# A change to a kernel

A Trainium2 kernel in Tile. Each change is traced through the code before it is run; then its result is given, and at the end why.

## The inputs

From the reference program:

~~~python
D_MODEL = 1024
BATCH = 1
SEQ = 512
DEPTH = 1
CONV_DIM = D_MODEL
CONV_KERNEL = 31
SSM_EXPAND = 2
SSM_DIM = SSM_EXPAND * D_MODEL
SSM_HEAD_DIM = 64
SSM_HEADS = SSM_DIM // SSM_HEAD_DIM
SSM_GROUPS = 4
SSM_STATE = 128
SSM_CONV = 4
SSM_CHUNK = 128
SSM_BC = 2 * SSM_GROUPS * SSM_STATE
FFN_DIM = 2816
FFN_CONV = 3
DN_ALPHA = (2 * DEPTH) ** 0.25
DN_BETA = (8 * DEPTH) ** -0.25
LN_EPS = 1e-5
RMS_EPS = 1e-5
IN_SIZES = (2 * CONV_DIM, SSM_DIM, SSM_DIM + SSM_BC, SSM_HEADS, D_MODEL, D_MODEL)
IN_DIM = sum(IN_SIZES)
DEPTH_2 = 2
N_META = 16
MIX_WIDTH = D_MODEL
ATTN_WIDTH = MIX_WIDTH // 2
CONV_WIDTH = MIX_WIDTH - ATTN_WIDTH
HEAD_DIM = 64
N_Q_HEADS = ATTN_WIDTH // HEAD_DIM
N_KV_HEADS = 2
GROUP = N_Q_HEADS // N_KV_HEADS
KV_WIDTH = N_KV_HEADS * HEAD_DIM
CONV_GROUPS = 8
CONV_K = 3
WINDOW = 128
BLOCK = 128
LEAD_PAD = BLOCK - N_META
ROPE_THETA = 500000.0
ROT_DIM = HEAD_DIM // 4
D_FF = 4 * D_MODEL
IN_WIDTH = ATTN_WIDTH + 2 * KV_WIDTH + 3 * CONV_WIDTH
def setup_inputs(seed=0):
    out = dict(first_inputs(seed))
    for name, value in second_inputs(seed + 1).items():
        if name != "x":
            out[name + "_2"] = value
    return out
def setup_inputs(seed=0):
    import zlib
    import numpy as np
    out = dict(_drawn_inputs(seed))
    spreads = {}
    factors = {'conv_dw_b': 4.177,
     'conv_ln_g': 3.74,
     'conv_ln_b': 7.72,
     'ssm_conv_b': 6.191,
     'ssm_d': 6.994,
     'ssm_norm_w': 3.715,
     'ffn_dw_b': 6.411,
     'sinks_2': 8.0}
    for name, (base, spread) in spreads.items():
        noise = np.random.default_rng([zlib.crc32(name.encode()), seed]).standard_normal(out[name].shape)
        drawn = base * np.exp(spread * noise) if base else spread * noise
        out[name] = __import__('jax').numpy.asarray(drawn.astype(out[name].dtype))
    for name, factor in factors.items():
        out[name] = (out[name] * factor).astype(out[name].dtype)
    return out
~~~

## The kernel

This version passes the check below. Parts that the changes do not touch are left out, as marked.

~~~python
from contextlib import ExitStack
import numpy as np
import concourse.bass as bass
import concourse.tile as tile
from concourse import mybir
from concourse._compat import with_exitstack
F32 = mybir.dt.float32
F32R = mybir.dt.float32r
BF16 = mybir.dt.bfloat16
I32 = mybir.dt.int32
AF = mybir.ActivationFunctionType
ALU = mybir.AluOpType
AX = mybir.AxisListType
PSUM = bass.MemoryType.PSUM
ALPHA = float(2.0 ** 0.25)
SHUF = list(range(8, 16)) + list(range(0, 8)) + list(range(16, 32))
VEC = [
    ("ln_in_g", 0, 8), ("ln_in_b", 0, 8), ("conv_dw_w", 0, 248), ("conv_dw_b", 0, 8),
    ("conv_ln_g", 0, 8), ("conv_ln_b", 0, 8), ("ssm_conv_w", 0, 96), ("ssm_conv_b", 0, 24),
    ("ssm_norm_w", 0, 16), ("ssm_d", 0, 16), ("ssm_dt_bias", 0, 1), ("ssm_a_log", 0, 1),
    ("ln1_g", 0, 8), ("ln1_b", 0, 8), ("ffn_dw_w", 0, 132), ("ffn_dw_b", 0, 44),
    ("ln2_g", 0, 8), ("ln2_b", 0, 8),
# ... lines 23 to 27 left out
VOFF = {}
NV = 0
# ... lines 30 to 32 left out
C_ID, C_ONE = 0, 128
C_COS, C_SIN = 256, 256 + 528
NC32 = 256 + 2 * 528
B_ID, B_SSD, B_ATT, B_SEL = 0, 128, 256, 512
# ... lines 37 to 39 left out
SEGX = [(16, 256, 128, 2), (272, 256, 128, 2)]
CH = 16
NBLK = 8 * 72 + 64 + 128 + 64 + 8 * 44 + 22 * 12 + 2 * (8 * 18 + 64 + 8 * 32 + 32 * 8 + 16 * 4)
NCHUNK = (NBLK + CH - 1) // CH
class Weights:
    def __init__(self, g, src, order):
        self.g, self.src, self.order = g, src, order
        self.raw, self.units, self.held = {}, {}, set()
        self.loaded = self.done = 0
    def hold(self, skip, n):
        u = (len(self.order) + 7) // 8 + skip
        assert u >= self.done, (u, self.done)
        self.held |= set(range(u, u + n))
    def load(self, parts):
        g, c = self.g, self.loaded
        self.loaded += 1
        r = self.raw[c] = g.wraw.tile([128, 2, 8, 128], F32, tag="raw", name="raw")
        src = self.src[c].rearrange("p (u k m) -> p u k m", u=2, k=8)
        n = 2 // parts
        for i in range(0, 2, n):
            g.dma(g.nc.sync, r[:, i:i + n], src[:, i:i + n])
            yield
    def _ahead(self, unit):
# ... lines 63 to 66 left out
        while self.done < min(2 * self.loaded, unit + (HAH if self.done in self.held else AHEAD)):
# ... lines 68 to 71 left out
            else:
                hi = g.whi.tile([128, 8, 128], F32R, tag="whi", name="whi")
                lo = g.wlo.tile([128, 8, 128], F32R, tag="wlo", name="wlo")
# ... lines 75 to 79 left out
    def take(self, desc):
        n = len(self.order)
        assert n < NBLK
        if n % 8 == 0:
            with self.g.tc.high_priority(offset=PRIO if n else P0):
                self._ahead(n // 8)
            self.units.pop(n // 8 - 1, None)
        self.order.append(desc)
        hi, lo = self.units[n // 8]
        return hi[:, n % 8], lo[:, n % 8]
# ... lines 90 to 92 left out
def block_kernel(ctx, tc, xin, meta, wst, wdt, vec, c32, c16, out, order):
# ... lines 94 to 96 left out
    pool = lambda n, b, **k: ctx.enter_context(tc.tile_pool(name=n, bufs=b, **k))
    const = pool("const", 1)
    g.wraw, g.whi, g.wlo = pool("wraw", 2), pool("whi", NW), pool("wlo", NW)
    pa, sm = pool("pa", NA), pool("sm", 6)
# ... lines 101 to 103 left out
    def A(name, dt=F32R):
        return new(pa, [128, 2, 528], dt, "A", name)
    def F(name, dt=F32):
        tag = FTAG.get(name, "Fe")
        return new(pfs[tag], [128, 528], dt, tag, name)
    turn = {"side": True, "pm": 0, "px": 0}
    def PM(name="pm"):
        turn["pm"] += 1
        z = not turn["side"] and turn["pm"] % 3 == 0
        return new(pz if z else pm, [128, 512], F32, "pz" if z else "pm", name)
    def PX(name="px"):
        turn["px"] += 1
        z = turn["side"] and turn["px"] % 2 == 0
        return new(pz if z else px, [128, 512], F32, "pz" if z else "px", name)
    def S(shape, name, dt=F32):
        return sm.tile(shape, dt, tag=name, name=name)
    DEP = mybir.DependencyInfo(mybir.DependencyClass.NoSync, mybir.DependencyReason.DATA)
    tags, taken, last_in = {}, set(), {}
    def new(pool_, shape, dt, tag, name):
        t = pool_.tile(shape, dt, tag=tag, name=name)
        tags[t.tensor.name] = tag
        return t
    def first(r, o):
        n = o.tensor.name
        if n in tags and n not in taken:
            taken.add(n)
            tag = tags[n]
            if tag in last_in:
                tc.add_manual_dep(r.ins, last_in[tag], DEP, reason="slot order")
            last_in[tag] = r.ins.name
        return r
    def tt(o, a, b, op):
        return first(nc.vector.tensor_tensor(o, a, b, op=op), o)
    def stt(o, a, c, b, op0, op1):
        return first(nc.vector.scalar_tensor_tensor(o, a, c, b, op0=op0, op1=op1), o)
    def ts(o, a, c, d, **k):
        return first(nc.vector.tensor_scalar(o, a, c, d, **k), o)
    def act(o, a, f, **k):
        return first(nc.scalar.activation(o, a, f, **k), o)
    def acopy(o, a):
        return first(nc.scalar.copy(o, a), o)
    def mmul(o, a, b, start, stop):
        r = first(nc.tensor.matmul(o, a, b, start=start, stop=stop), o)
        return r
    def transpose(o, a, i):
        return first(nc.tensor.transpose(o, a, i), o)
    def dma(q, o, a):
        return first(q.dma_start(o, a), o)
    def memset(o, v):
        return first(nc.vector.memset(o, v), o)
    g.dma = dma
    g.tt, g.act_copy, g.A = tt, acopy, A
    tasks = []
    def start(gen, every=0):
        t = [gen, every, every / 2]
        if every:
            tasks.append(t)
        else:
            finish(t)
        return t
    def finish(t):
        for _ in t[0]:
            pass
        if t in tasks:
            tasks.remove(t)
    def tick():
        for t in list(tasks):
            t[2] += 1
            while t[2] >= t[1]:
                t[2] -= t[1]
                if next(t[0], tasks) is tasks:
                    tasks.remove(t)
                    break
    cc = const.tile([128, C_COS], F32, tag="cc", name="cc")
    cb16 = const.tile([128, NC16], BF16, tag="cb16", name="cb16")
    vv = const.tile([128, NV], F32, tag="vv", name="vv")
    xr = []
    with tc.high_priority(offset=100000):
# ... lines 182 to 192 left out
    ident, ones = (cc[:, o:o + 128] for o in (C_ID, C_ONE))
# ... lines 194 to 197 left out
    def V(name, i=0, l=0):
        o = VOFF[name, l] + i
        return vv[:, o:o + 1]
    mhalf = const.tile([128, 4], F32, tag="mhalf", name="mhalf")
    nc.vector.memset(mhalf, -0.5)
    def rsqrt(v, p, n):
        y = S([128, 4], "rs_y")[:p, :n]
        nc.gpsimd.tensor_tensor(y, v, mhalf[:p, :n], op=ALU.pow)
        return y
    def colsum(acc, tk, nt):
        ps = PX("pcs")
        with tc.high_priority(offset=-LATE):
            for j in range(nt):
                mmul(ps[:tk, j:j + 1], acc[:, j * tk:(j + 1) * tk], ones[:, 0:1], start=True,
                     stop=True)
        return ps[:tk, :nt]
    def meansq(acc, tk, nt, width, eps):
        ps = colsum(acc, tk, nt)
        v = S([128, 4], "msv")[:tk, :nt]
        if isinstance(eps, float):
            ts(v, ps, 1.0 / width, eps, op0=ALU.mult, op1=ALU.add)
        else:
            stt(v, ps, 1.0 / width, eps, op0=ALU.mult, op1=ALU.add)
        return v
    def rstd_bcast(acc, tk, nt, width, eps):
        v = meansq(acc, tk, nt, width, eps)
        r = rsqrt(v, tk, nt)
        ps = PX("pbc")
        with tc.high_priority(offset=-LATE2):
            for j in range(nt):
                mmul(ps[:, j * tk:(j + 1) * tk], r[:, j:j + 1].to_broadcast([tk, 128]),
                     ident[:tk, :tk], start=True, stop=True)
        return ps[:, 0:nt * tk]
    def split(dst, src):
        acopy(dst[0], src)
        tt(dst[1], src, dst[0].bitcast(F32), op=ALU.subtract)
    def gemm(acts, name, segs, mt, kt0=0):
        pss = [PM() for _ in segs]
        n = len(acts)
        for k in range(n):
            hi, lo = ws.take((name, kt0 + k, mt))
            for p, (c0, cn) in zip(pss, segs):
                mmul(p[:, :cn], hi, acts[k][:, 0, c0:c0 + cn], start=(k == 0), stop=False)
                mmul(p[:, :cn], hi, acts[k][:, 1, c0:c0 + cn], start=False, stop=False)
            for p, (c0, cn) in zip(pss, segs):
                mmul(p[:, :cn], lo, acts[k][:, 0, c0:c0 + cn], start=False, stop=(k == n - 1))
            tick()
        return [p[:, :cn] for p, (c0, cn) in zip(pss, segs)]
    def gemm_ko(acts, name, ms):
        pss = [PM() for _ in ms]
        for k, x in enumerate(acts):
            for m, p in zip(ms, pss):
                hi, lo = ws.take((name, k, m))
                mmul(p, hi, x[:, 0, 0:512], start=(k == 0), stop=False)
                mmul(p, hi, x[:, 1, 0:512], start=False, stop=False)
                mmul(p, lo, x[:, 0, 0:512], start=False, stop=(k == len(acts) - 1))
        return pss
    def gemm_ab(acts, name, ms, segs, evac, then=None, kt0=0, first=None, again=False, bank=False,
                ko=False):
        n = len(acts)
        blk, pss = {}, {}
        def part(m, si, ks):
            c0, cn = segs[si][:2]
            if bank:
                if m not in pss:
                    pss[m] = PM()
                p = pss[m][:, si * cn:(si + 1) * cn]
            else:
                if (m, si) not in pss:
                    pss[m, si] = PM()
                p = pss[m, si][:, :cn]
            for k in ks:
                if (m, k) not in blk or again:
                    blk[m, k] = ws.take((name, kt0 + k, m))
                hi, lo = blk[m, k]
                mmul(p, hi, acts[k][:, 0, c0:c0 + cn], start=(k == 0), stop=False)
                mmul(p, hi, acts[k][:, 1, c0:c0 + cn], start=False, stop=False)
                mmul(p, lo, acts[k][:, 0, c0:c0 + cn], start=False, stop=(k == n - 1))
                tick()
            if ks[-1] == n - 1:
                evac(m, si, pss[m] if bank else p)
        k0 = {}
        if first is not None:
            for m in ms[:first[0]]:
                part(m, 0, range(first[1]))
                k0[m] = first[1]
            first[2]()
        for si in range(2):
            if ko:
                for k in range(n):
                    for m in ms:
                        part(m, si, [k])
            else:
                for m in ms:
                    part(m, si, range(0 if si else k0.get(m, 0), n))
            if si == 0 and then is not None:
                then()
    class Sum:
        def __init__(self, cn, late=0):
            self.late = late
            self.t, self.cn, self.n, self.prev = F("sum")[:, :cn], cn, 0, None
        def square(self, x):
            self.flush()
            if self.n == 0:
                act(self.t, x, AF.Square)
            else:
                self.prev = F("sq")[:, :self.cn]
                act(self.prev, x, AF.Square)
            self.n += 1
        def flush(self):
            if self.prev is not None:
                with tc.high_priority(offset=-self.late):
                    tt(self.t, self.t, self.prev, op=ALU.add)
                self.prev = None
            return self.t
    ALL = [(0, 512)]
    def layer_norm(tiles, seg, cb, acc=None):
        c0, cn, tk, nt = seg
        sl = slice(c0, c0 + cn)
        if acc is None:
            acc = F("lnacc")[:, :cn]
            tt(acc, tiles[0][:, sl], tiles[1][:, sl], op=ALU.add)
            for i in range(2, 8):
                tt(acc, acc, tiles[i][:, sl], op=ALU.add)
                yield
        mu = PX("pmu")[:, :cn]
        mmul(mu, ones, acc, start=True, stop=True)
        sq = Sum(cn)
        for i in range(8):
            x = tiles[i][:, sl]
            stt(x, mu, -1.0 / 1024, x, op0=ALU.mult, op1=ALU.add)
            sq.square(x)
            yield
        sq.flush()
        r = rstd_bcast(sq.t, tk, nt, 1024, 1e-5)
        for i in range(8):
            x = tiles[i][:, sl]
# ... lines 335 to 337 left out
    def run(gen):
        for _ in gen:
            pass
# ... lines 341 to 347 left out
    for q in range(4):
        with tc.high_priority(offset=STP * (5 - q)):
            for j in range(2):
                nc.vector.bn_stats(st[:, q, j, :], xr[q][:, j * 512:(j + 1) * 512])
            nc.vector.bn_aggr(mv[:, q, :], st[:, q].rearrange("p a b -> p (a b)"))
            o = slice(q, q + 1)
            ts(lv[:, o], mv[:, q, 1:2], 1e-5, None, op0=ALU.add)
            tc.keep_in_program_order(nc.gpsimd.tensor_tensor(lr[:, o], lv[:, o], mhalf[:, 0:1], op=ALU.pow))
            if q < 3:
                nc.gpsimd.tensor_tensor(nm[:, o], mv[:, q, 0:1], lr[:, o], op=ALU.mult)
                nc.gpsimd.tensor_tensor(nm[:, o], zero4[:, o], nm[:, o], op=ALU.subtract)
                act(xr[q], xr[q], AF.Identity, scale=lr[:, o], bias=nm[:, o])
            else:
                x0, x1 = (xr[q][:, j * 512:(j + 1) * 512] for j in range(2))
# ... lines 362 to 364 left out
    for f in range(9):
        if f < 8:
            ps = PX("ptr")
            for q in range(4):
                transpose(ps[:, q * 128:(q + 1) * 128], xr[q][:, f * 128:(f + 1) * 128], ident)
            t = F("xt")[:, 0:512]
            act(t, ps, AF.Identity, scale=V("ln_in_g", f), bias=V("ln_in_b", f))
            xts.append(t)
        if f:
            h_ = hA[f - 1]
            if f % 2:
                first(nc.vector.tensor_copy(h_[:, 0, 0:512], xts[f - 1]), h_)
            else:
                acopy(h_[:, 0, 0:512], xts[f - 1])
            tt(h_[:, 1, 0:512], xts[f - 1], h_[:, 0, 0:512].bitcast(F32), op=ALU.subtract)
    for name, n in (("conv_dw_w", 248), ("conv_ln_g", 8), ("conv_ln_b", 8), ("ssm_conv_w", 96),
                    ("ssm_conv_b", 24), ("ffn_dw_w", 66), ("ffn_dw_b", 22)):
        o = VOFF[name, 0]
        ts(vv[:, o:o + n], vv[:, o:o + n], 0.5, None, op0=ALU.mult)
    vts, cts = {}, {}
    def conv31(i):
        v = vts[i]
        if i % 2 == 0:
            cts["t"] = A(f"c{i}", F32)
        c = cts[i] = cts["t"][:, i % 2, 0:512]
        act(c, v, AF.Identity, scale=V("conv_dw_w", i * 31 + 30), bias=V("conv_dw_b", i))
        with tc.high_priority(offset=-CONV):
            for j in range(29, -1, -1):
                s = 30 - j
                stt(c[:, s:], v[:, :512 - s], V("conv_dw_w", i * 31 + j), c[:, s:],
                    op0=ALU.mult, op1=ALU.add)
    def glu(i):
# ... lines 397 to 403 left out
        v = vts["t"][:, i % 2, 0:512]
        act(v, pg_, AF.Tanh, scale=0.5)
        stt(v, v, 1.0, pa_, op0=ALU.add, op1=ALU.mult)
        vts[i] = v
        conv31(i)
    DT = {}
    def time_steps():
        raw = A("wdt", F32).rearrange("p a b -> p (a b)")[:, 0:1024]
        dma(nc.scalar, raw, wdt)
        wh, wl = (A(f"wdt{j}").rearrange("p a b -> p (a b)")[:, 0:1024] for j in range(2))
        split((wh, wl), raw)
        ps = PM("pdt")
        for k in range(8):
            sl = slice(k * 128, (k + 1) * 128)
            mmul(ps, wh[:, sl], hA[k][:, 0, 0:512], start=(k == 0), stop=False)
            mmul(ps, wh[:, sl], hA[k][:, 1, 0:512], start=False, stop=False)
            mmul(ps, wl[:, sl], hA[k][:, 0, 0:512], start=False, stop=(k == 7))
        yield
        w = lambda name: F(name)[:, 0:128]
        x, e, u, s = w("dtx"), w("dte"), w("dtu"), w("dts")
        for c in range(4):
            q = slice(32 * c, 32 * c + 32)
            act(x[q], ps[q, c * 128:(c + 1) * 128], AF.Identity, bias=V("ssm_dt_bias")[q])
        stt(e, x, -1.0, x, op0=ALU.mult, op1=ALU.max)
        act(e, e, AF.Exp, scale=-1.0)
        ts(u, e, 2.0, None, op0=ALU.add)
        nc.vector.reciprocal(u, u)
        tt(s, e, u, op=ALU.mult)
        tt(e, s, s, op=ALU.mult)
        ts(u, e, 1.0 / 17, 1.0 / 15, op0=ALU.mult, op1=ALU.add)
        for n in (13, 11, 9, 7, 5, 3, 1):
            tt(u, u, e, op=ALU.mult)
            ts(u, u, 1.0 / n, None, op0=ALU.add)
        tt(u, u, s, op=ALU.mult)
        ts(x, x, 0.0, None, op0=ALU.max)
        stt(x, u, 2.0, x, op0=ALU.mult, op1=ALU.add)
        ah = S([128, 1], "ahead")
        act(ah, V("ssm_a_log"), AF.Exp)
# ... lines 442 to 445 left out
        tok = const.tile([128, 4, 4, 32], F32, tag="tok", name="tok")
        dtT, nacs, dtds, cd = (tok[:, i] for i in range(4))
        pt = PX("pdt2")
        transpose(pt[:, 0:128], x, ident)
        transpose(pt[:, 128:256], u, ident)
        pv = pt[:, 0:256].rearrange("p (i c h) -> p i c h", i=2, c=4)
        first(nc.vector.tensor_copy(dtT, pv[:, 0]), dtT)
        ts(nacs, pv[:, 1], -1.0, None, op0=ALU.mult)
        ahl = F("ahl", BF16)[:, 0:512]
        b16 = F("dtb", BF16)[:, 0:128]
# ... lines 456 to 462 left out
        yield
        pl = PX("plast")
        mmul(pl[:, 0:128], ident[:, 127:128].to_broadcast([128, 128]), nacs.rearrange("p c h -> p (c h)"), start=True, stop=True)
        plv = pl[:, 0:128].rearrange("p (c h) -> p c h", c=4)
        act(cd, plv, AF.Exp, scale=-1.0)
        tt(dtds, nacs, plv, op=ALU.subtract)
        act(dtds, dtds, AF.Exp)
        tt(dtds, dtT, dtds, op=ALU.mult)
        DT["t"] = ahl, dtT, nacs, dtds, cd
    XG, YN = {}, {}
    def xbc_tile(m, dst):
        ps, = gemm(hA, "w_in", ALL, 32 + m)
        act(dst, ps, AF.Identity, scale=V("ssm_conv_w", m * 4 + 3), bias=V("ssm_conv_b", m))
        for j in (2, 1, 0):
            s = 3 - j
            stt(dst[:, s:], ps[:, :512 - s], V("ssm_conv_w", m * 4 + j), dst[:, s:],
                op0=ALU.mult, op1=ALU.add)
        th = F("th")[:, 0:512]
        act(th, dst, AF.Tanh)
        stt(dst, th, 1.0, dst, op0=ALU.add, op1=ALU.mult)
    def ssd_in(gr):
        bc = A(f"bc{gr}", F32)
        xbc_tile(16 + gr, bc[:, 0, 0:512])
        xbc_tile(20 + gr, bc[:, 1, 0:512])
        xs = [A(f"x{gr}_{j}", F32) for j in range(2)]
        for j in range(4):
            xbc_tile(4 * gr + j, xs[j // 2][:, j % 2, 0:512])
        XG[gr] = (bc, xs)
    def ssd_core(gr):
        ahl, dtT, nacs, dtds, cd = DT["t"]
        bc, xs_ = XG[gr]
        bT, cT = bc[:, 0, 0:512], bc[:, 1, 0:512]
        pcb = PX("pcb")
        for c in range(4):
            sl = slice(c * 128, (c + 1) * 128)
            mmul(pcb[:, sl], bT[:, sl], cT[:, sl], start=True, stop=True)
        cbs = F("cbs")[:, 0:512]
        acopy(cbs, pcb)
        pbt = PX("pbt")
        for c in range(3):
            transpose(pbt[:, c * 128:(c + 1) * 128], bT[:, c * 128:(c + 1) * 128], ident)
        btok = F("btok")[:, 0:384]
        acopy(btok, pbt[:, 0:384])
        pend = []
        def flush():
            while pend:
                pend.pop(0)()
        for hf in range(2):
            X = xs_[hf]
# ... lines 512 to 516 left out
            for cp in range(2):
                pt = PX("ptx")
                for c in range(2):
                    for t in range(2):
                        cs = (2 * cp + c) * 128
                        transpose(pt[:, (2 * c + t) * 128:(2 * c + t + 1) * 128],
                                            X[:, t, cs:cs + 128], ident)
                pv = pt.rearrange("p (c h q) -> p c h q", c=2, h=4)
                bb = lambda a, n: a[:, 2 * cp:2 * cp + n, h0:h0 + 4, None].to_broadcast([128, n, 4, 64])
                tt(v4(xt[:, 2 * cp:2 * cp + 2]), pv, bb(dtT, 2), op=ALU.mult)
                n = 2 if cp == 0 else 1
                tt(v4(xd[:, 2 * cp:2 * cp + n]), pv[:, 0:n], bb(dtds, n), op=ALU.mult)
            yield
            for c in range(3):
                ps = PX("pst")[:, 0:256]
                mmul(ps, btok[:, c * 128:(c + 1) * 128], xd[:, c, :], start=True, stop=True)
                if c == 0:
                    acopy(pr[:, 0, :], ps)
                else:
                    pq = pr[:, c, :].rearrange("p (h q) -> p h q", h=4)
                    tt(pq, pr[:, c - 1, :].rearrange("p (h q) -> p h q", h=4),
                       cd[:, c, h0:h0 + 4, None].to_broadcast([128, 4, 64]), op=ALU.mult)
                    tt(pr[:, c, :], pr[:, c, :], ps, op=ALU.add)
            yield
            for t in range(2):
                h = h0 + 2 * t
                flush()
                pE = PX("pE")[:, 0:384]
                for r in range(2):
                    mmul(pE[64 * r:64 * r + 64], sel[:, h + r:h + r + 1].to_broadcast([128, 64]),
                         ahl[:, 128:512], start=True, stop=True)
                e = F("e")[:, 0:384]
                act(e, pE, AF.Exp)
                po = PX("po")[:, 0:384]
                for c in range(3):
                    mmul(po[:, c * 128:(c + 1) * 128], pr[:, c, 128 * t:128 * t + 128],
                         cT[:, (c + 1) * 128:(c + 2) * 128], start=True, stop=True)
                tt(e, e, po, op=ALU.mult)
                x_ = X[:, t, 0:512]
                d = V("ssm_d", 4 * gr + 2 * hf + t)
                stt(x_[:, 128:512], x_[:, 128:512], d, e, op0=ALU.mult, op1=ALU.add)
                act(x_[:, 0:128], x_[:, 0:128], AF.Copy, scale=d)
                decs = []
                for r in range(2):
                    pA = PX("pA")
                    mmul(pA, sel[:, h + r:h + r + 1].to_broadcast([128, 128]), ahl, start=True,
                         stop=False)
                    mmul(pA, identb, mask_ssd, start=False, stop=True)
                    dec = F("dec")[:, 0:512]
                    for c in range(4):
                        sl = slice(c * 128, (c + 1) * 128)
                        act(dec[:, sl], pA[:, sl], AF.Exp, bias=nacs[:, c, h + r:h + r + 1])
                    tt(dec, dec, cbs, op=ALU.mult)
                    decs.append(dec)
                    if r == 0:
                        yield
                def products(t=t, decs=decs, xt=xt, x_=x_):
                    py = PX("py")
                    for c in range(4):
                        sl = slice(c * 128, (c + 1) * 128)
                        for r in range(2):
                            hc = 64 * (2 * t + r)
                            mmul(py[64 * r:64 * r + 64, sl], xt[:, c, hc:hc + 64], decs[r][:, sl],
                                 start=True, stop=True)
                    tt(x_, x_, py, op=ALU.add)
                pend.append(products)
                yield
        flush()
    def ssd_gate(gr):
        _, xs_ = XG.pop(gr)
        acc = F("zacc")[:, 0:512]
        for j in range(4):
            ps, = gemm(hA, "w_in", ALL, 16 + 4 * gr + j)
            y = xs_[j // 2][:, j % 2, 0:512]
            th = F("zth")[:, 0:512]
            act(th, ps, AF.Tanh, scale=0.5)
            stt(th, th, 1.0, ps, op0=ALU.add, op1=ALU.mult)
            stt(y, th, 0.5, y, op0=ALU.mult, op1=ALU.mult)
            if j == 0:
                act(acc, y, AF.Square)
# ... lines 597 to 601 left out
    def ssd_norm(gr, acc, xs_):
        r = rstd_bcast(acc, 128, 4, 512, 1e-5)
        for j in range(4):
            y = xs_[j // 2][:, j % 2, 0:512]
            stt(y, y, V("ssm_norm_w", 4 * gr + j), r, op0=ALU.mult, op1=ALU.mult)
            yn = A(f"yn{gr}_{j}")
            split((yn[:, 0, 0:512], yn[:, 1, 0:512]), y)
            YN[4 * gr + j] = yn
            yield
    CN = {}
    def conv_norm():
        def cb(i):
            x = cts[i]
            w = F("cw")[:, 0:512]
            act(w, x, AF.Identity, scale=V("conv_ln_g", i), bias=V("conv_ln_b", i))
            act(x, x, AF.Tanh, scale=V("conv_ln_g", i), bias=V("conv_ln_b", i))
            stt(x, x, 1.0, w, op0=ALU.add, op1=ALU.mult)
            CN[i] = A(f"cn{i}")
            split((CN[i][:, 0, 0:512], CN[i][:, 1, 0:512]), x)
            del cts[i]
        yield from layer_norm([cts[i] for i in range(8)], (0, 512, 128, 4), cb)
    gate = {}
    def gate_tile(which, m):
        pg, = gemm(hA, "w_in", ALL, 56 + 8 * which + m)
        if which == 1:
            t = F("gb")[:, 0:512]
        else:
            if m % 2 == 0:
                gate["t"] = A(f"ga{m}", F32)
            t = gate["t"][:, m % 2, 0:512]
        act(t, pg, AF.Tanh, scale=0.5)
        gate[which, m] = t
    part = {}
    def ssm_out(half, m):
        ps, = gemm([YN[8 * half + k] for k in range(8)], "w_ssm_out", ALL, m, kt0=8 * half)
        if half == 0:
            if m % 2 == 0:
                part["t"] = A(f"part{m}", F32)
            part[m] = part["t"][:, m % 2, 0:512]
            acopy(part[m], ps)
        else:
            t = gate.pop((1, m))
            tt(part[m], part[m], ps, op=ALU.add)
            stt(part[m], t, 1.0, part[m], op0=ALU.add, op1=ALU.mult)
    mix = []
    def conv_out(m):
        ps, = gemm([CN[k] for k in range(8)], "w_conv_out", ALL, m)
        t = gate.pop((0, m))
        stt(t, t, 1.0, ps, op0=ALU.add, op1=ALU.mult)
        tt(t, t, part[m], op=ALU.add)
        x = A(f"mix{m}")
        act(x[:, 0, 0:512], t, AF.Copy, scale=0.5)
        stt(x[:, 1, 0:512], t, 0.5, x[:, 0, 0:512].bitcast(F32), op0=ALU.mult, op1=ALU.subtract)
        mix.append(x)
    for i in range(8):
        glu(i)
        if i == DTI:
            start(time_steps(), EV['dt'])
    ssd_in(0)
    t = start(ssd_core(0), EV['core0'])
    ssd_in(1)
    finish(t)
    n0 = ssd_gate(0)
    t = start(ssd_core(1), EV['core1'])
    ssd_in(2)
    finish(t)
    n = ssd_gate(1)
    t = start(ssd_core(2), EV['core2'])
    gate_tile(0, 0)
    gate_tile(0, 1)
    finish(n0)
    finish(n)
    for m in range(8):
        ssm_out(0, m)
    finish(t)
    n0 = ssd_gate(2)
    ssd_in(3)
    t = start(ssd_core(3), EV['core3'])
    for m in range(2, 8):
        gate_tile(0, m)
    finish(t)
    n = ssd_gate(3)
    gate_tile(1, 0)
    gate_tile(1, 1)
    finish(n0)
    finish(n)
    turn["side"] = False
    t = start(conv_norm(), EV['cn'])
    for m in range(8):
        if m < 6:
            gate_tile(1, m + 2)
        ssm_out(1, m)
    finish(t)
    ws.hold(8, 6)
    for m in range(8):
        conv_out(m)
    RS = {}
    def residual(m, si, ps):
        if m % 2 == 0 and si == 0:
            RS["t"] = A(f"r{m}", F32)
        if si == 0:
            RS[m] = RS["t"][:, m % 2, :]
        c0, cn = SEG512[si][:2]
        r = RS[m][:, 16 + c0:16 + c0 + cn]
        s = hA[m].bitcast(F32)
        stt(r, s[:, 0, c0:c0 + cn], ALPHA, ps, op0=ALU.mult, op1=ALU.add)
        stt(r, s[:, 1, c0:c0 + cn], ALPHA, r, op0=ALU.mult, op1=ALU.add)
        if m == 0:
            RS["acc", si] = F("racc")[:, 0:256]
        elif m == 1:
            tt(RS["acc", si], RS[0][:, 16 + c0:16 + c0 + cn], r, op=ALU.add)
        else:
            tt(RS["acc", si], RS["acc", si], r, op=ALU.add)
    def x_seg(si):
        c0, cn, tk, nt = SEG512[si]
        return 16 + c0, cn, tk, nt
    def ln1(si):
        c0, cn, _, _ = SEG512[si]
        def cb(i):
            x = RS[i][:, 16 + c0:16 + c0 + cn]
            hi, lo = hA[i][:, 0, c0:c0 + cn], hA[i][:, 1, c0:c0 + cn]
            act(hi, x, AF.Identity, scale=V("ln1_g", i), bias=V("ln1_b", i))
            ts(x, x, V("ln1_g", i), V("ln1_b", i), op0=ALU.mult, op1=ALU.add)
            tt(lo, x, hi.bitcast(F32), op=ALU.subtract)
        yield from layer_norm([RS[i] for i in range(8)], x_seg(si), cb, RS["acc", si])
    ws.hold(8, 6)
    pend = []
    gemm_ab(mix, "w_o", range(8), SEG512, residual, lambda: pend.append(start(ln1(0), EV['ln1'])))
    pend.append(start(ln1(1)))
    def conv3(dst, ps, m):
        act(dst, ps, AF.Identity, scale=V("ffn_dw_w", m * 3 + 2), bias=V("ffn_dw_b", m))
        for j in (1, 0):
            s = 2 - j
            stt(dst[:, s:], ps[:, :512 - s], V("ffn_dw_w", m * 3 + j), dst[:, s:],
                op0=ALU.mult, op1=ALU.add)
    ff, cgs = [], {}
    def up_evac(m, si, ps):
        if si == 0:
            return
        if m < 22:
            cg = cgs[m] = F("cg")[:, 0:512]
            conv3(cg, ps, m)
            th = F("fth")[:, 0:512]
            act(th, cg, AF.Tanh)
            stt(cg, th, 1.0, cg, op0=ALU.add, op1=ALU.mult)
        else:
            cv = F("cv")[:, 0:512]
# ... lines 749 to 751 left out
            split((f[:, 0, 16:528], f[:, 1, 16:528]), cv)
            ff.append(f)
    ms = [m for i in range(22) for m in (i, 22 + i)]
    finish(pend.pop(0))
    gemm_ab(hA, "w_ffn_up", ms[:FU], SEG512, up_evac, lambda: finish(pend.pop(0)), bank=True, ko=KF)
    for m in ms[FU:]:
        ps, = gemm(hA, "w_ffn_up", ALL, m)
        up_evac(m, 1, ps)
    def pre_tile(i, nxt, sl, sq):
        gain, l, dst = nxt["gain"], nxt["layer"], nxt["acts"]
        x, hi, lo = h[i][:, sl], dst[i][:, 0, sl], dst[i][:, 1, sl]
        act(hi, x, AF.Copy, scale=V(gain, i, l))
        stt(lo, x, V(gain, i, l), hi.bitcast(F32), op0=ALU.mult, op1=ALU.subtract)
        sq.square(x)
    def pre_scale(sq, si, seg, nxt):
        c0, cn, tk, nt = seg
        sq.flush()
        yield
        if nxt["square"]:
            v = meansq(sq.t, tk, nt, 1024, 1e-6)
            nxt["eps", si] = S([128, 4], "eps")[:tk, :nt]
            stt(nxt["eps", si], v, 1e-6, v, op0=ALU.mult, op1=ALU.mult)
        else:
            acopy(nxt["rb"][:, c0:c0 + cn], rstd_bcast(sq.t, tk, nt, 1024, 1e-6))
    def ln2(si):
        c0, cn, tk, nt = x_seg(si)
        seg = SEG528[si]
        sl = slice(seg[0], seg[0] + seg[1])
        sq = Sum(264, SUML)
        def cb(i):
            act(h[i][:, c0:c0 + cn], h[i][:, c0:c0 + cn], AF.Identity, scale=V("ln2_g", i),
                bias=V("ln2_b", i))
            if si == 0:
                dma(nc.sync, h[i][:, 0:16], meta[:, i * 16:(i + 1) * 16])
            pre_tile(i, pre, sl, sq)
        yield from layer_norm(h, (c0, cn, tk, nt), cb, RS["acc", si])
        scales.append(start(pre_scale(sq, si, seg, pre), EV['ps']))
    def post_pre(fs, sums, segs, si, gain, l, nxt, eps):
        c0, cn, tk, nt = segs[si]
        sl = slice(c0, c0 + cn)
        sums[si].flush()
        r = rstd_bcast(sums[si].t, tk, nt, 1024, eps(si))
        sq = Sum(cn, SUML)
        for i in range(8):
            f = fs[i][:, sl]
            stt(f, f, V(gain, i, l), r, op0=ALU.mult, op1=ALU.mult)
            tt(h[i][:, sl], h[i][:, sl], f, op=ALU.add)
            if nxt is None:
                dma(nc.sync if i % 2 else nc.scalar, out[i, :, c0 - 16:c0 - 16 + cn], h[i][:, sl])
            else:
                pre_tile(i, nxt, sl, sq)
            yield
        if nxt is not None:
            scales.append(start(pre_scale(sq, si, segs[si], nxt), EV['ps']))
    def normed(ys, gain, l, seg, dst):
        c0, cn, tk, nt = seg
        sl = slice(c0, c0 + cn)
        sq = Sum(cn)
        for i in range(4):
            sq.square(ys[i][:, sl])
        sq.flush()
        r = rstd_bcast(sq.t, tk, nt, 512, 1e-6)
        for i in range(4):
            y = ys[i][:, sl]
            stt(y, y, V(gain, i, l), r, op0=ALU.mult, op1=ALU.mult)
            split((dst[i][:, 0, sl], dst[i][:, 1, sl]), y)
            if i % 2:
                yield
    def attention(l, Q, K, vt, vm, yP, norm, norms):
        def unit(b, pr):
            if b == 0:
                q0, nq, k0, nk, j0 = 0, 16, 0, 16, 128
            elif b == 1:
                q0, nq, k0, nk, j0 = 16, 128, 0, 144, 112
            else:
                q0, nq, k0, nk, j0 = 16 + 128 * (b - 1), 128, 16 + 128 * (b - 2), 256, 0
            sc = [PX("psc")[:nq, 0:2 * nk].rearrange("p (i k) -> p i k", i=2) for _ in range(2)]
            for i in range(2):
                for j, (a, kk) in enumerate(((0, 0), (1, 0), (0, 1))):
                    for r in range(2):
                        ro = slice(64 * r, 64 * r + 64)
                        mmul(sc[r][:, i, :], Q[2 * pr + i][ro, a, q0:q0 + nq],
                             K[ro, kk, k0:k0 + nk], start=(j == 0), stop=(j == 2))
            ex = []
            for r in range(2):
                so = VOFF["sinks", l] + 4 * pr + 2 * r
                sk = vv[:nq, so:so + 2]
                st = S([128, 6, 2], "att")
                m, nm, es, sm_, den = (st[:nq, j, :] for j in range(5))
                p = F("p")[:nq, 0:2 * nk].rearrange("p (i k) -> p i k", i=2)
                for i in range(2):
                    first(nc.vector.tensor_tensor_reduce(
                        p[:, i, :], sc[r][:, i, :], mask_att[:nq, j0:j0 + nk], 0.125,
                        sk[:, i:i + 1], op0=ALU.add, op1=ALU.max, accum_out=m[:, i:i + 1]), p)
                ts(nm, m, -1.0, None, op0=ALU.mult)
                tt(es, sk, m, op=ALU.subtract)
                for i in range(2):
                    act(p[:, i, :], p[:, i, :], AF.Exp, bias=nm[:, i:i + 1],
                        accum_out=sm_[:, i:i + 1])
                act(es, es, AF.Exp)
                ex.append((p, es, sm_, den))
            yield
            if b < 2:
# ... lines 855 to 858 left out
            for p, es, sm_, den in ex:
                tt(den, sm_, es, op=ALU.add)
                nc.vector.reciprocal(den, den)
                for i in range(2):
                    ts(p[:, i, :], p[:, i, :], den[:, i:i + 1], None, op0=ALU.mult)
                pt = PX("ppt")
                pT = F("pT")[:, 0:512]
                for j, (o, n, _) in enumerate(kbs):
                    for i in range(2):
                        c = (2 * j + i) * 128
                        transpose(pt[:n, c:c + nq], p[:, i, o:o + n], ident[:nq, :nq])
                v3 = lambda t, j, n: t[:n, 256 * j:256 * j + 256].rearrange("p (i q) -> p i q", i=2)[:, :, :nq]
                if b < 2:
                    for j, (o, n, _) in enumerate(kbs):
                        acopy(v3(pT, j, n), v3(pt, j, n))
                else:
                    acopy(pT, pt)
                pTs.append(pT)
            yield
            po = PX("po")
            for i in range(2):
                for j, (o, n, v) in enumerate(kbs):
                    for r in range(2):
                        mmul(po[64 * r:64 * r + 64, 128 * i:128 * i + nq], v[:n, 64 * r:64 * r + 64],
                             pTs[r][:n, (2 * j + i) * 128:(2 * j + i) * 128 + nq],
                             start=(j == 0), stop=(j == len(kbs) - 1))
# ... lines 885 to 887 left out
        live = []
        for n in range(len(units) + LAG + LAG2):
            if n >= LAG + LAG2:
                run(live[n - LAG - LAG2])
            if n < len(units):
                live.append(unit(*units[n]))
                next(live[n])
            if LAG <= n < len(units) + LAG:
                next(live[n - LAG])
            if n >= LAG + LAG2 and units[n - LAG - LAG2] == (2, 1):
                norms.append(start(norm(0), EV['an']))
            yield
        norms.append(start(norm(1)))
    def operand(gain, layer, square, acts):
        return {"gain": gain, "layer": layer, "square": square, "acts": acts[:8],
                "rb": None if square else F("rb")}
    h, scales = [], []
    pre = operand("mix_pre_g", 0, False, ff)
    for m in range(4):
        ps, = gemm(ff, "w_ffn_down", [(16, 512)], m)
        for si in range(2):
            residual(m, si, ps[:, 256 * si:256 * si + 256])
    def begin_ln2():
        h.extend(RS[i] for i in range(8))
        pend.append(start(ln2(0), EV['ln2']))
    ws.hold(22, WI)
    gemm_ab(ff, "w_ffn_down", range(4, 8), SEGX, residual, begin_ln2, again=True)
    pend.append(start(ln2(1)))
    S528 = [(0, 264), (264, 264)]
    for l in range(2):
        psegs = SEG528 if l == 0 else SEGX
        gsegs = [(c0, cn) for (c0, cn, _, _) in psegs]
        one = S528 if l == 0 else [(16, 512)]
        w_in, w_out, w_up, w_down = (f"{n}{l}" for n in ("w_in_2_", "w_out_2_", "w_up_2_", "w_down_2_"))
        trig = A("trig", F32)
        dma(nc.sync, trig.rearrange("p a b -> p (a b)"), c32[:, C_COS:C_COS + 1056])
        cos, sin = trig[:, 0, :], trig[:, 1, :]
        acts, rb = pre["acts"], pre["rb"]
        qkv, qkv_pair = {}, {}
        def qkv_tile(m):
            if m // 2 not in qkv_pair:
                qkv_pair[m // 2] = A("qkv", F32)
            return qkv_pair[m // 2][:, m % 2, :]
        def proj(dst, p, c0, cn):
            tt(dst[:, c0:c0 + cn], p, rb[:, c0:c0 + cn], op=ALU.mult)
        def rope(x, sl):
            sw = F("rsw")
            first(nc.vector.stream_shuffle(sw[:, sl], x[:, sl], SHUF), sw)
            tt(x[:, sl], x[:, sl], cos[:, sl], op=ALU.mult)
            tt(sw[:, sl], sw[:, sl], sin[:, sl], op=ALU.mult)
            tt(x[:, sl], x[:, sl], sw[:, sl], op=ALU.add)
        KV = {}
        def qkv_done(m):
            x = qkv.pop(m)
            if m == 4:
                rope(x, slice(0, 528))
                K = KV["k"] = A("k")
                split((K[:, 0, :], K[:, 1, :]), x)
            elif m == 5:
                vt = F("vt")[:, 0:512].rearrange("p (b d) -> p b d", b=4)
                vm = const.tile([16, 128], F32, tag="vm", name="vm")
                KV["v"] = vt, vm
                pt = PX("pvt")
                for b in range(4):
                    transpose(pt[:, b * 128:(b + 1) * 128], x[:, 16 + b * 128:144 + b * 128], ident)
                acopy(vt.rearrange("p b d -> p (b d)"), pt)
                pt = PX("pvm")
                transpose(pt[:16, 0:128], x[:, 0:16], ident)
                acopy(vm, pt[:16, 0:128])
            else:
                sl = slice(0 if l == 0 else 16, 528)
                rope(x, sl)
                q = A(f"q{m}")
# ... lines 961 to 963 left out
        def qkv_evac(m, si, ps):
            wait.append((m, si, ps))
            if m == 4:
                return
# ... lines 968 to 986 left out
        norms = []
        turn["side"] = True
        att = start(attention(l, [KV[i] for i in range(4)], KV["k"], *KV["v"], yP,
                              lambda si: normed(ya, "attn_out_g", l, psegs[si], yn[0:4]), norms), EV['att'])
        cP = [A(f"yc{i}", F32) for i in range(2)]
        yc = [cP[i // 2][:, i % 2, :] for i in range(4)]
        sl = slice(one[0][0], 528)
        ws.hold(12, WO)
        for j in range(4):
# ... lines 996 to 1000 left out
            y = yc[j]
            act(y, u, AF.Copy, scale=V("conv_w", j * 3 + 2, l))
            for k in (1, 0):
                s = 2 - k
                stt(y[:, s:], u[:, :528 - s], V("conv_w", j * 3 + k, l), y[:, s:],
                    op0=ALU.mult, op1=ALU.add)
            bg = F("cbg")
# ... lines 1008 to 1015 left out
        o = [oP[i // 2][:, i % 2, :] for i in range(8)]
        sums = [Sum(psegs[si][1]) for si in range(2)]
        def out_evac(m, si, ps):
            c0, cn = gsegs[si]
            acopy(o[m][:, c0:c0 + cn], ps)
            sums[si].square(ps)
        pre = operand("mlp_pre_g", l, True, yn)
        ws.hold(8, UP)
        post = lambda si: pend.append(start(post_pre(o, sums, psegs, si, "mix_post_g", l, pre, lambda si: 1e-6),
                                            EV['post'] * (1 - si)))
        gemm_ab(yn, w_out, range(8), gsegs, out_evac, lambda: post(0),
                first=(FO, 4, lambda: [run(normed(yc, "conv_out_g", l, psegs[si], yn[4:8]))
                                     for si in range(2)]))
        post(1)
        mlp = pre
        acts = mlp["acts"]
        fP = [A(f"f{i}", F32) for i in range(4)]
        f = [fP[i // 2][:, i % 2, :] for i in range(8)]
        fsums = None
        for half in range(2):
            r2 = {}
            def up_evac2(m, si, ps, sg=gsegs):
                c0, cn = sg[si]
                if m not in r2:
                    r2[m] = A(f"r2_{m}")
                x = r2[m]
                t = F("relu")[:, :cn]
                act(t, ps, AF.Relu)
                act(x[:, 0, c0:c0 + cn], t, AF.Square)
                tt(t, t, t, op=ALU.mult)
                tt(x[:, 1, c0:c0 + cn], t, x[:, 0, c0:c0 + cn].bitcast(F32), op=ALU.subtract)
            ms = list(range(16 * half, 16 * half + 16))
            if half == 0:
                finish(pend.pop(0))
                gemm_ab(acts, w_up, ms[:UP], gsegs, up_evac2, lambda: finish(pend.pop(0)), ko=KO)
            for m in (ms[UP:] if half == 0 else ms):
                for si, p in enumerate(gemm(acts, w_up, one, m)):
                    up_evac2(m, si, p, one)
            ra = [r2[m] for m in ms]
            def down_evac(m, si, ps, sg=gsegs):
                c0, cn = sg[si]
                fm = f[m][:, c0:c0 + cn]
                if half == 0:
                    acopy(fm, ps)
                else:
                    tt(fm, fm, ps, op=ALU.add)
                    fsums[si].square(fm)
            while scales:
                finish(scales.pop(0))
            if half == 1:
                fsums = [Sum(psegs[si][1]) for si in range(2)]
            sg = gsegs if half else one
            for m in range(4 if half else 8):
                for si, p in enumerate(gemm(ra, w_down, sg, m, kt0=16 * half)):
                    down_evac(m, si, p, sg)
        pre = operand("mix_pre_g", 1, False, ra) if l == 0 else None
        if l == 0:
            ws.hold(16, WI)
        post = lambda si: pend.append(start(post_pre(f, fsums, psegs, si, "mlp_post_g", l, pre,
                                                     lambda si: mlp["eps", si]),
                                            EV['post2'] * (1 - si)))
        gemm_ab(ra, w_down, range(4, 8), gsegs, down_evac, lambda: post(0), kt0=16, again=True)
        post(1)
    while pend:
        finish(pend.pop(0))
    assert len(order) == NBLK, (len(order), NBLK)
WI, UP, WO, FO, FU = 5, 4, 6, 6, 6
KO, KF, KI = 1, 0, 0
PRIO, P0, STP, CONV = 300, 10, 1000, 3000
SUML, LATE, LATE2 = 10, 40, 60
AHEAD, HAH, LAG, LAG2 = 1, 3, 1, 1
DTI = 1
EV = {"dt": 16, "core0": 6, "core1": 3, "core2": 7, "core3": 6, "cn": 4.5, "sn": 10, "att": 9,
      "ln1": 3, "ps": 4, "an": 4, "ln2": 0, "post": 5, "post2": 1.5}
NA, NW = 33, 2
NF = {"Fe": 4, "Fc": 4, "Fs": 6}
FTAG = {n: "Fc" for n in ("sum", "sq", "diag", "racc", "lnacc", "rb", "cw")}
FTAG.update({n: "Fs" for n in ("cbs", "btok", "e", "dec", "p", "pT", "vt", "ahl", "dtb")})
def _constants():
    import ml_dtypes
    c = np.zeros((128, NC32), np.float32)
    c[:, C_ID:C_ID + 128] = np.eye(128)
    c[:, C_ONE:C_ONE + 128] = 1.0
    pos = np.arange(528, dtype=np.float32)
    inv = np.power(np.float32(500000.0), -np.arange(0, 16, 2, dtype=np.float32) / np.float32(16))
    ang = (pos[:, None] * inv[None, :]).astype(np.float32)
    cos, sin = np.cos(ang).T, np.sin(ang).T
    c[:, C_COS:C_COS + 528] = 1.0
    for r in (0, 64):
        c[r:r + 8, C_COS:C_COS + 528] = cos
        c[r + 8:r + 16, C_COS:C_COS + 528] = cos
        c[r:r + 8, C_SIN:C_SIN + 528] = -sin
        c[r + 8:r + 16, C_SIN:C_SIN + 528] = sin
    b = np.zeros((128, NC16), np.float32)
    b[:, B_ID:B_ID + 128] = np.eye(128)
    s = np.arange(128)
    m = np.where(s[:, None] <= s[None, :], 0.0, -1e30)
    b[:, B_SSD:B_SSD + 128] = m
    for p in range(96):
        b[p, B_SEL + p % 32] = 1.0
    j = np.arange(256)
    m = np.where((j[None, :] <= s[:, None] + 128) & (j[None, :] > s[:, None]), 0.0, -1e30)
    b[:, B_ATT:B_ATT + 256] = m
    return c, b.astype(ml_dtypes.bfloat16)
_PERM = np.concatenate([np.r_[64 * i:64 * i + 64, 64 * (4 + i):64 * (4 + i) + 64] for i in range(4)])
def _vectors(inp):
    v = np.zeros((128, NV), np.float32)
    def put(name, l, a):
        v[:, VOFF[name, l]:VOFF[name, l] + a.shape[1]] = a
    cols = lambda a: a.reshape(-1, 128).T
    taps = lambda a: a.reshape(a.shape[0], -1, 128).transpose(2, 1, 0).reshape(128, -1)
# ... lines 1127 to 1134 left out
    for n in ("ssm_dt_bias", "ssm_a_log"):
        put(n, 0, np.tile(inp[n][0], 4)[:, None])
    for l in range(2):
        for n in ("mix_pre_g", "conv_out_g", "mix_post_g", "mlp_pre_g", "mlp_post_g"):
            put(n, l, cols(inp[n + "_2"][l]))
        put("attn_out_g", l, cols(inp["attn_out_g_2"][l][_PERM]))
# ... lines 1141 to 1160 left out
def _build():
    import concourse.bacc as _bacc
    nc = _bacc.Bacc("TRN2", target_bir_lowering=False, num_devices=1)
    shapes = [("xin", (512, 1024), F32), ("meta", (128, 128), F32), ("wst", (NCHUNK, 128, CH * 128), F32),
              ("wdt", (128, 1024), F32), ("vec", (128, NV), F32), ("c32", (128, NC32), F32),
              ("c16", (128, NC16), BF16)]
    args = [nc.dram_tensor(n, s, d, kind="ExternalInput").ap() for n, s, d in shapes]
    args.append(nc.dram_tensor("out", (8, 128, 512), F32, kind="ExternalOutput").ap())
    order = []
    with tile.TileContext(nc) as tc:
        block_kernel(tc, *args, order)
    return nc, order
def kernel(**inputs):
# ... lines 1174 to 1178 left out
    arrays = {
# ... lines 1180 to 1182 left out
        "wdt": np.ascontiguousarray(np.tile(wd, (1, 1, 4)).reshape(128, 1024)),
# ... lines 1184 to 1189 left out
~~~

## The check

Each version is built for the chip and then run in the instruction-level simulator with its race detector on. The run must end, and the outputs must be finite and agree with the reference within bounds. A version can fail by a data race, a semaphore race, a deadlock, NaN or inf, wrong values, a read of memory that it has not written, or a refusal by the build. The simulator fills memory that was never written with NaN and refuses most reads of bytes that still belong to an earlier tile. Tile gives a tile its slot at its first write; tiles of one tag take their slots in the order in which the code first writes them, while other ready work may be reordered; a deadlock over slots is found when the kernel is built. The race detector takes semaphore waits and drains, with what follows from them, as order. Queue order serves between TensorE's matmuls and transposes, except in the row-tile case below; on another engine it does not order a compute instruction's write after an earlier compute instruction's read, whatever the distance. It also counts as data races, when nothing orders them, two engines on one PSUM bank and 32-partition quadrant, reads included; two matmuls from different row tiles of one tiling mode into one bank and quadrant; and two Pool instructions in which different Q7 cores both read or both write the same 16 partitions, the cores being counted from each operand's start partition. A wait on an engine's compute instruction covers its earlier compute instructions. Most reads of SBUF or PSUM bytes last written under another tensor's name are refused, padding included.

## Change 1, to the kernel above

~~~diff
--- before.py
+++ after.py
@@ -695,10 +695,11 @@
     ws.hold(8, 6)
     for m in range(8):
         conv_out(m)
-    RS = {}
+    RS, hP = {}, []
     def residual(m, si, ps):
         if m % 2 == 0 and si == 0:
             RS["t"] = A(f"r{m}", F32)
+            hP.append(RS["t"])
         if si == 0:
             RS[m] = RS["t"][:, m % 2, :]
         c0, cn = SEG512[si][:2]
@@ -803,6 +804,32 @@
             yield
         if nxt is not None:
             scales.append(start(pre_scale(sq, si, segs[si], nxt), EV['ps']))
+    def last(fs, fP, sums, seg, gain, l, eps):
+        c0, cn, tk, nt = seg
+        sl = slice(c0, c0 + cn)
+        ps = PX("pcs")[:tk, :nt]
+        for j in range(nt):
+            for t in (sums.t, sums.prev):
+                mmul(ps[:, j:j + 1], t[:, j * tk:(j + 1) * tk], ones[:, 0:1], start=(t is sums.t),
+                     stop=(t is sums.prev))
+        v = S([128, 4], "msv")[:tk, :nt]
+        stt(v, ps, 1.0 / 1024, eps, op0=ALU.mult, op1=ALU.add)
+        r = rsqrt(v, tk, nt)
+        for i in range(8):
+            act(fs[i][:, sl], fs[i][:, sl], AF.Copy, scale=V(gain, i, l))
+        pb = PX("pbc")[:, 0:cn]
+        for j in range(nt):
+            mmul(pb[:, j * tk:(j + 1) * tk], r[:, j:j + 1].to_broadcast([tk, 128]), ident[:tk, :tk],
+                 start=True, stop=True)
+        for i in range(4):
+            f2, h2 = fP[i][:, :, sl], hP[i - 4][:, :, sl]
+            tt(f2, f2, pb[:, None, :].to_broadcast([128, 2, cn]), op=ALU.mult)
+            if i < 2:
+                first(nc.gpsimd.tensor_tensor(h2, h2, f2, op=ALU.add), h2)
+            else:
+                tt(h2, h2, f2, op=ALU.add)
+            dma(nc.sync if i % 2 else nc.scalar,
+                out[2 * i:2 * i + 2, :, c0 - 16:c0 - 16 + cn].rearrange("i p c -> p i c"), h2)
     def normed(ys, gain, l, seg, dst):
         c0, cn, tk, nt = seg
         sl = slice(c0, c0 + cn)
@@ -1075,9 +1102,11 @@
                                                      lambda si: mlp["eps", si]),
                                             EV['post2'] * (1 - si)))
         gemm_ab(ra, w_down, range(4, 8), gsegs, down_evac, lambda: post(0), kt0=16, again=True)
-        post(1)
+        if l == 0:
+            post(1)
     while pend:
         finish(pend.pop(0))
+    last(f, fP, fsums[1], psegs[1], "mlp_post_g", 1, mlp["eps", 1])
     assert len(order) == NBLK, (len(order), NBLK)
 WI, UP, WO, FO, FU = 5, 4, 6, 6, 6
 KO, KF, KI = 1, 0, 0
~~~

### Trace

1. The diff, hunk by hunk.
   - `RS, hP = {}, []` and `hP.append(RS["t"])`: each [128, 2, 528] F32 "A" tile made in `residual` is also kept in a list. No new tile.
   - New `last(fs, fP, sums, seg, gain, l, eps)`: two PX banks ("pcs", "pbc"), small tiles "msv" and "rs_y", in-place work on `fs` and on pairs of `fP` and `hP`, and four DMAs into `out`. It adds two GpSimd tensor_tensor instructions.
   - End of the layer loop: `post(1)` runs only for `l == 0`; after pending generators finish, `last(...)` handles segment 1 of layer 1.

2. Which tiles does `hP[i - 4]` name? `residual` appends only when `m % 2 == 0 and si == 0`. The `w_o` call appends for m = 0, 2, 4, 6. The `w_ffn_down` work appends for m = 0, 2 from the `range(4)` loop and m = 4, 6 from `gemm_ab(ff, ..., range(4, 8), ...)`. The list has 8 entries. For i = 0, 1, 2, 3 the index is -4, -3, -2, -1, which are the second-pass tiles for m = 0, 2, 4, 6. `h.extend(RS[i] ...)` runs in `begin_ln2`, after si = 0 of m = 7, so `h[2i]` and `h[2i+1]` are halves 0 and 1 of `hP[i-4]`. The names and bytes are the same ones that `post_pre` used.

3. Does the list keep the first four tiles' slots occupied? The "A" pool has 33 buffers. The lists `mix` (8 tiles), `ff` (22) and `YN` (16) already keep 46 Python references, more than 33, so a slot's release cannot hang on Python references. Release follows the accessors, and the first four tiles gain no accessor. No "A" tile is added at the end.

4. Is `sums.prev` set when `last` reads it? For layer 1, `fsums[1].square` is called in half 1 for m = 0..3, then for m = 4..7 in si = 1. At the first call n = 0 and `t` gets the square. At calls 2 to 8 the previous `prev` is flushed into `t`, then a new `prev` is written. After m = 7, `t` holds the squares of m = 0..6 and `prev` that of m = 7. Only `post_pre` with si = 1 would have flushed again, and `if l == 0` drops it. The pending `post(0)` flushes `sums[0]` alone. The two terms are exactly the eight squares.

5. Can the "Fc" slot (4 buffers) of `prev` be reused first? After the last square nothing with tags "sum", "sq" or "rb" is first written: `post_pre` of si = 0 makes `Sum(cn, SUML)`, but with `nxt is None` never writes it, so it takes no slot. The live tiles are two sums and up to two squares, as during the half-1 loop.

6. The sum of columns. Segment 1 of `SEGX` is (272, 256, 128, 2), so tk = 128, nt = 2. For j = 0: matmul of `t[:, 0:128]` with start, then of `prev[:, 0:128]` with stop, into column 0. For j = 1: columns 128:256 into column 1. Does the second start damage column 0? The Trainium skill says that a starting matmul clears the written-bits over the bank and its quadrants but leaves data; column 0's group is already closed, so its value stands. Within a group nothing starts between the two matmuls. The identity tests are sound: `sums.t` and `sums.prev` are plain attributes, so each is the same object both times, and `t` never equals `prev`.

7. `stt(v, ps, 1.0 / 1024, eps, ...)`: ps is [128, 2] in PSUM, eps [128, 2] in SBUF. `mlp["eps", 1]` is written in `pre_scale`, which `while scales: finish(...)` completes in layer 1 before down-projection. `mlp` after the loop is layer 1's. One PSUM input, as in `meansq`. `rsqrt` on GpSimd reads `v` and `mhalf`, both SBUF.

8. Gain: `act(fs[i][:, sl], ..., AF.Copy, scale=V(gain, i, l))` with l = 1 gives f times gain. The squares were taken earlier in `down_evac`; that ScalarE read precedes this write, and both are tracked accesses to the tile. The norm is therefore over ungained f, as before. `f` and `fP` are layer 1's, with `f[i] = fP[i // 2][:, i % 2, :]`.

9. Broadcast: `pb` is [128, 256] of one bank, two matmuls of 128 columns with K = 128, as `rstd_bcast` did. `pb[:, None, :].to_broadcast([128, 2, cn])` is a zero-step middle dim; `bb` in `ssd_core` uses the same indexing with None last. The partition dim remains dim 0. The product takes one PSUM and one SBUF input, legal by the Trainium skill, which allows VectorE one tensor input from PSUM. f2 is [128, 2, 256] at columns 272:528 of each half, inside 528.

10. The additions: for i = 0, 1 GpSimd adds h2 and f2, both SBUF F32, so the PSUM ban is untouched. Could this race with VectorE? f2 is written by VectorE and read by Pool, h2 is written by Pool and read by DMA; each is a Tile-tracked edge across engines. The two Pool instructions touch different tiles, and every operand starts at partition 0, so each Q7 core has its own 16 partitions. `first(...)` on h2 finds the name in `taken` and adds no edge. For i = 2, 3 VectorE has both inputs starting at partition 0, thus one quadrant.

11. The output: `out[2*i:2*i+2, :, 256:512]` rearranged to [128, 2, 256] matches h2; i = 0..3 covers m = 0..7. `post_pre` of si = 0 writes columns 0:256, disjoint in DRAM, and reads `h` at 16:272, disjoint from 272:528. The SBUF side steps partitions in dim 0 only, as the Trainium skill requires of a DMA.

12. Sequence: `post(0)` is the only entry of `pend` that layer 1's last projection adds; the lines that empty layer 0's entries are partly left out, but `while pend` finishes any remainder before `last`. PX tiles take their turn through `new`/`first` in code order: "pcs" is read by `stt`, then "pbc" is written; no reader waits behind a later tile. `len(order)` is unchanged, since `last` takes no weights.

13. Weighing: the riskiest new access is the matmul read of the unflushed `sums.prev`, closed by `self.prev = F("sq")` at the eighth square with no later flush for segment 1. Next is `hP[i - 4]`, closed by the eight appends. The small remaining risk is the builder's handling of the middle-dim PSUM broadcast. The forecast is that the version passes.

Verdict before the run: it passes the check (chance of passing: 92 in 100).

### Result

The version passed the check. It also gave the right result on a Trainium2 chip.

## Why change 1 passed

A near version deadlocked:

~~~text
DeadlockException: Deadlock detected!
Tile ff43_7458 (needed by I-7459, InstTensorCopy from kernel.py::144) is waiting for a slot of tag 'A' of pool 'pa' (bufs=33); all of that tag's slots are held by ff22_5907, ff23_5970, ff24_6033, ff25_6108, ff26_6183, ff27_6258, ff28_6333, ff29_6408, ff30_6483, ff31_6558, ff32_6633, ff33_6708, ff34_6783, ff35_6858, ff36_6933, ff37_7008, ff38_7083, ff39_7158, ff40_7233, ff41_7308, ff42_7383, h0_110, h1_111, h2_112, h3_113, h4_114, h5_115, h6_116, h7_117, r0_5064, r2_5131, r4_5194, r6_5257.
[cut]
~~~

From that version to this one:

~~~diff
--- before.py
+++ after.py
@@ -809,6 +809,6 @@
         sl = slice(c0, c0 + cn)
         ps = PX("pcs")[:tk, :nt]
-        for t in (sums.t, sums.prev):
-            for j in range(nt):
+        for j in range(nt):
+            for t in (sums.t, sums.prev):
                 mmul(ps[:, j:j + 1], t[:, j * tk:(j + 1) * tk], ones[:, 0:1], start=(t is sums.t),
                      stop=(t is sums.prev))
@@ -823,5 +823,5 @@
                  start=True, stop=True)
         for i in range(4):
-            f2, h2 = fP[i][:, :, sl], hP[i][:, :, sl]
+            f2, h2 = fP[i][:, :, sl], hP[i - 4][:, :, sl]
             tt(f2, f2, pb[:, None, :].to_broadcast([128, 2, cn]), op=ALU.mult)
             if i < 2:
~~~

The place most likely to break was which tiles `last` names through `hP`. `hP.append(RS["t"])` runs for m = 0, 2, 4, 6 in the `w_o` pass and again in the `w_ffn_down` pass, so the list has eight entries. `hP[i - 4]` takes the last four, which `h.extend(RS[i] for i in range(8))` already uses to the end; the first four get no access after `ln1`.

The near version had `hP[i]`, the first four: r0, r2, r4, r6 in the message. Their last accessor then stood at the kernel's end, behind values that need `ff43`. The message counts ff22 to ff42 (21), h0 to h7 (8) and those four: all 33 slots of tag "A". `ff43` would be the 34th; without the four, 22 + 8 = 30 fit. The rule, from message and code: a slot stays held until the tile's last accessor.

The other differing line is the loop order. With t outside, the second `start` clears column 0's written-bit while its group is open, so by the Trainium skill's PSUM rule `sums.prev` would overwrite column 0 (not run; no program was built). With j outside, each group closes first.

The trace in hindsight. The forecast was right. Step 2 decided it by counting the eight appends, and step 3 by noting that the first four tiles gain no accessor; the near version's message shows the cost of missing that. Step 6 closed the other difference by the same PSUM rule that the older loop order would break.

One false detail, in step 4: "At calls 2 to 8 the previous `prev` is flushed". At call 2 `prev` is still None, so flushes fall at calls 3 to 8, six of them; the conclusion, m = 0..6 in `t` and m = 7 in `prev`, holds. Step 12 rested partly on left-out lines for layer 0's entries. The result settles the doubt about the middle-dim PSUM broadcast.

To carry over. When a late step indexes a list of tiles filled by two passes, count the appends and check which pass each index names: one late access to an earlier pass's tile holds its slot until then. When two column groups share a PSUM bank, check that each group closes before the next `start`.
